# A change to a kernel

A Trainium2 kernel in raw Bass. Each change is traced through the code before it is run; then its result is given, and at the end why.

## The inputs

From the reference program:

~~~python
D_MODEL = 1024
BATCH = 1
SEQ = 512
DEPTH = 1
LRU_WIDTH = 512
LRU_BLOCKS = 8
LRU_BLOCK_DIM = LRU_WIDTH // LRU_BLOCKS
LRU_CONV = 4
LRU_C = 8.0
N_HEADS = 8
HEAD_DIM = 64
ATT_WIDTH = N_HEADS * HEAD_DIM
MIX_WIDTH = LRU_WIDTH + ATT_WIDTH
IN_WIDTH = 2 * LRU_WIDTH + 3 * ATT_WIDTH
MOBA_BLOCK = 256
MOBA_TOPK = 3
Q_CHUNK = 32
D_FF = 3072
FFN_CONV = 3
PLE_DIM = 256
EPS = 1e-6
NEG = -1e30
kernel_name = "hymba_rglru_moba_convffn_ple"
_drawn_inputs = setup_inputs
def setup_inputs(seed: int = 0) -> dict:
    key = jax.random.key(seed)
    ks = jax.random.split(key, 24)
    f32 = jnp.float32
    def nrm(k, shape, scale):
        return jax.random.normal(k, shape, f32) * scale
    def gain(k, shape):
        return 1.0 + 0.05 * jax.random.normal(k, shape, f32)
    u = jax.random.uniform(ks[9], (DEPTH, LRU_WIDTH), f32, 0.9, 0.999)
    a0 = u ** (1.0 / LRU_C)
    lru_lambda = jnp.log(a0) - jnp.log1p(-a0)
    return {
        "x": nrm(ks[0], (BATCH, SEQ, D_MODEL), 1.0),
        "p": nrm(ks[1], (DEPTH, BATCH, SEQ, PLE_DIM), 1.0),
        "ln_mix": gain(ks[2], (DEPTH, D_MODEL)),
        "w_in": nrm(ks[3], (DEPTH, D_MODEL, IN_WIDTH), D_MODEL ** -0.5),
        "conv_w": nrm(ks[4], (DEPTH, LRU_CONV, LRU_WIDTH), LRU_CONV ** -0.5),
        "conv_b": nrm(ks[5], (DEPTH, LRU_WIDTH), 0.01),
        "gate_a_w": nrm(ks[6], (DEPTH, LRU_BLOCKS, LRU_BLOCK_DIM, LRU_BLOCK_DIM), LRU_BLOCK_DIM ** -0.5),
        "gate_a_b": nrm(ks[7], (DEPTH, LRU_WIDTH), 0.01),
        "gate_x_w": nrm(ks[8], (DEPTH, LRU_BLOCKS, LRU_BLOCK_DIM, LRU_BLOCK_DIM), LRU_BLOCK_DIM ** -0.5),
        "gate_x_b": nrm(ks[10], (DEPTH, LRU_WIDTH), 0.01),
        "lru_lambda": lru_lambda,
        "q_gain": gain(ks[11], (DEPTH, HEAD_DIM)),
        "k_gain": gain(ks[12], (DEPTH, HEAD_DIM)),
        "w_out": nrm(ks[13], (DEPTH, MIX_WIDTH, D_MODEL), MIX_WIDTH ** -0.5),
        "ln_ffn": gain(ks[14], (DEPTH, D_MODEL)),
        "w_up": nrm(ks[15], (DEPTH, D_MODEL, 2 * D_FF), D_MODEL ** -0.5),
        "ffn_conv_w": nrm(ks[16], (DEPTH, FFN_CONV, D_FF), FFN_CONV ** -0.5),
        "ffn_conv_b": nrm(ks[17], (DEPTH, D_FF), 0.01),
        "w_down": nrm(ks[18], (DEPTH, D_FF, D_MODEL), D_FF ** -0.5),
        "ln_ple": gain(ks[19], (DEPTH, D_MODEL)),
        "w_ple_gate": nrm(ks[20], (DEPTH, D_MODEL, D_MODEL), D_MODEL ** -0.5),
        "w_ple_proj": nrm(ks[21], (DEPTH, PLE_DIM, D_MODEL), PLE_DIM ** -0.5),
    }
def setup_inputs(seed=0):
    import zlib
    import numpy as np
    out = dict(_drawn_inputs(seed))
    spreads = {}
    factors = {'gate_a_b': 64.0,
     'gate_x_b': 60.922,
     'q_gain': 6.474,
     'k_gain': 7.162,
     'ffn_conv_b': 8.0,
     'ln_ple': 7.356,
     'conv_b': 2.798}
    for name, (base, spread) in spreads.items():
        noise = np.random.default_rng([zlib.crc32(name.encode()), seed]).standard_normal(out[name].shape)
        drawn = base * np.exp(spread * noise) if base else spread * noise
        out[name] = __import__('jax').numpy.asarray(drawn.astype(out[name].dtype))
    for name, factor in factors.items():
        out[name] = (out[name] * factor).astype(out[name].dtype)
    return out
~~~

## The kernel

This version passes the check below. Parts that the changes do not touch are left out, as marked.

~~~python
from contextlib import ExitStack
import concourse.bass as bass
from concourse import mybir
F32 = mybir.dt.float32
F32R = mybir.dt.float32r
I32 = mybir.dt.int32
ALU = mybir.AluOpType
ACT = mybir.ActivationFunctionType
AX = mybir.AxisListType
P = 128
T = 512
TT = T // P
D = 1024
KD = D // P
LRU = 512
LT = LRU // P
HEADS = 8
DH = 64
PAIRS = HEADS // 2
FF = 3072
FT = FF // P
PLE = 256
EPS = 1e-6
NEG = -1e30
RING = 4
CW = 1024
KB = 1024
C_XL = 0
C_GL = C_XL + LT
C_Q = C_GL + LT
C_K = C_Q + 4
C_V = C_K + 4
C_OL = C_V + 4
C_OA = C_OL + 4
C_UP = C_OA + 4
C_DN = C_UP + 2 * FT
C_PP = C_DN + 3 * KD
C_PG = C_PP + 2
N_CHUNKS = C_PG + 8
V_LN_MIX, V_CONV_W, V_CONV_B, V_BA, V_BX, V_LAM = 0, 8, 24, 28, 32, 36
V_LN_FFN, V_LN_PLE, V_QG, V_KG, NA = 40, 48, 56, 57, 58
V_FCW, V_FCB, NB = 58, 58 + 3 * FT, 4 * FT
NV = NA + NB
SCORES = ([((0, 3, 4, 0), (1, 3, 5, 0)), ((0, 1, 6, 0),)],
          [((0, 2, 4, 0), (1, 2, 5, 0)), ((0, 0, 4, 384), (1, 0, 5, 384)), ((1, 1, 6, 0),)])
STEPS = 2 * PAIRS
V_ORDER = (3, 0, 1, 2)
TURNED = [(0, 0, 512, (0,)), (512, 1, 512, (1, 3)), (1024, 2, 256, (2,))]
PV_BANK = 7
TEND = 0
FILL_BANK = [3, 7, 3, 3, 3, 3, 3, 3]
OA_BANK = [3, 4, 5, 6, 0, 1, 2, 7]
S_OFF = {3: 0, 2: 512, 0: 896, 1: 1024}
PT_OFF = {0: 0, 1: 512, 3: 896, 2: 1024}
S_COLS = 1280
def slope(h):
    return 2.0 ** (-8.0 * (h + 1) / HEADS)
def build(nc, x, x_t, p_t, lead_in, weights, vectors, gates, out):
    with ExitStack() as ctx:
        arena = 203 * KB
        base = [nc.sbuf_base + 31 & ~31]
        def at(name, shape, offset, dt=F32):
            return nc.alloc_sbuf_tensor_at(name, shape, dt, offset=base[0] + offset)
        def sem(name):
            return ctx.enter_context(nc.semaphore(name))
# ... lines 66 to 69 left out
        uhi = at("uhi", [P, KD, T], 64 * KB, F32R)
        ulo = at("ulo", [P, KD, T], 80 * KB, F32R)
        BIG = 96 * KB
# ... lines 73 to 85 left out
        qkThi = [at("qThi", [P, PAIRS, T], BIG + 76 * KB, F32R), at("kThi", [P, PAIRS, T], BIG + 84 * KB, F32R)]
        qkTlo = [at("qTlo", [P, PAIRS, T], 207 * KB, F32R), at("kTlo", [P, PAIRS, T], BIG, F32R)]
# ... lines 88 to 97 left out
        TMP = 192 * KB
# ... lines 99 to 112 left out
        lead = at("lead", [P, KD + 2 * P], TMP + 6 * KB)
        junk = [at("junk0", [P, D], TMP + 2 * KB), at("junk1", [P, D], 207 * KB)]
        ptok = at("ptok", [P, 2, T], 207 * KB)
        pThi = at("pThi", [P, 2, T], 211 * KB, F32R)
        pTlo = at("pTlo", [P, 2, T], 215 * KB, F32R)
        ss1, rstd1 = (small[:, 4 * i:4 * i + 4] for i in range(2))
        z4, az4, e4, w4, s4, q4, h4 = (small[:, 16 + 4 * i:20 + 4 * i] for i in range(7))
        lam4 = vec[:, V_LAM:V_LAM + LT]
        spe4 = at("spe4", [P, LT], C0 + 2304)
        hb8 = at("hb8", [P, 2 * LT], C0 + 2336)
        assert C0 + 2400 + 160 <= 207 * KB and base[0] + 219 * KB <= nc.sbuf_usable_end
        def parts(st):
            return [part for group in SCORES[st % 2] for part in group]
        def parts_upto(st):
            return sum(len(parts(i)) for i in range(st))
        bank = [ctx.enter_context(nc.psum_tensor(f"bank{i}", [P, 512], F32)) for i in range(8)]
        mbank = [bank[i] for i in (3, 4, 0, 1, 2, 5, 6, 7)]
        slab_in = [sem(f"slab_in{k}") for k in range(KD)]
        raw_in = [sem(f"raw_in{s}") for s in range(RING)]
        w_hi, w_lo = sem("w_hi"), sem("w_lo")
        chunk_done = sem("chunk_done")
        x_in = [sem(f"x_in{j}") for j in range(TT)]
        vec_in, gw_in, p_in = sem("vec_in"), sem("gw_in"), sem("p_in")
        half_in = [sem(f"half_in{k}") for k in range(KD + 1)]
        half_hi, half_lo, xl_done = sem("half_hi"), sem("half_lo"), sem("xl_done")
        ident_ok, dist_ok, pool_step = sem("ident_ok"), sem("dist_ok"), sem("pool_step")
        sp_step, sp_ok = sem("sp_step"), sem("sp_ok")
        exp_lam, exp_ok_lru, row_sq = sem("exp_lam"), sem("exp_ok_lru"), sem("row_sq")
        u_hi, u_lo = sem("u_hi"), sem("u_lo")
        ss_step, ms_ok, std_ok, rstd_ok = sem("ss_step"), sem("ms_ok"), sem("std_ok"), sem("rstd_ok")
        diag_ok, bc_done, rbc_ok = sem("diag_ok"), sem("bc_done"), sem("rbc_ok")
        lx_ok = sem("lx_ok")
        xs_ok, tap_ok, conv_step, gs_ok, gelu_ok = (sem(n) for n in ("xs_ok", "tap_ok", "conv_step", "gs_ok", "gelu_ok"))
        gw_hi, gw_lo, xc_hi, xc_lo = sem("gw_hi"), sem("gw_lo"), sem("xc_hi"), sem("xc_lo")
        gates_done, r_ok, i_ok, tanh_ok, sqrt_ok = (sem(n) for n in ("gates_done", "r_ok", "i_ok", "tanh_ok", "sqrt_ok"))
        den_ok, lru_step, y_ok, y_hi, y_lo = (sem(n) for n in ("den_ok", "lru_step", "y_ok", "y_hi", "y_lo"))
        sq_ok, red_ok, qk_step, qk_ms, qk_std, qk_norm_ok = (
            sem(n) for n in ("sq_ok", "red_ok", "qk_step", "qk_ms", "qk_std", "qk_norm_ok"))
        qk_t, qkT_hi, qkT_lo = sem("qk_t"), sem("qkT_hi"), sem("qkT_lo")
        v_hi, v_lo, qg_ok = sem("v_hi"), sem("v_lo"), sem("qg_ok")
        s_done, logit_ok, exp_ok, rinv_ok, prob_ok, top_ok = (
            sem(n) for n in ("s_done", "logit_ok", "exp_ok", "rinv_ok", "prob_ok", "top_ok"))
        pt_done, prT_hi, prT_lo, pv_done = (sem(n) for n in ("pt_done", "prT_hi", "prT_lo", "pv_done"))
        pv_moved, att_ok, att_hi, att_lo = (sem(n) for n in ("pv_moved", "att_ok", "att_hi", "att_lo"))
        half_done = sem("half_done")
        part_ok = sem("part_ok")
        res_add = sem("res_add")
        sqr, acc_ok, sos_done = sem("sqr"), sem("acc_ok"), sem("sos_done")
        g_out, f_tap, f_conv, f_gelu, v_out, f_prod, act_hi, act_lo = (
            sem(n) for n in ("g_out", "f_tap", "f_conv", "f_gelu", "v_out", "f_prod", "act_hi", "act_lo"))
        p_hi, p_lo, pp_done, pp_ok = (sem(n) for n in ("p_hi", "p_lo", "pp_done", "pp_ok"))
        last_done = sem("last_done")
# ... lines 165 to 167 left out
        def _(sp):
            def load(c, s):
                if isinstance(c, int) and c < 2 * RING:
                    sp.wait_ge(half_lo, 2 * (c - RING) + 3)
                else:
                    sp.wait_ge(w_lo, c - (2 * RING - 1))
                sp.dma_start(raw[s][:, :], weights[bass.ds(c * P, P), :]).then_inc(raw_in[s], 16)
            def load_slab(k):
                sp.dma_start(res[:, k, :], x_t[:, k, :]).then_inc(slab_in[k], 16)
            def load_x(j):
                sp.dma_start(xtok[:, j, :], x[j * P:(j + 1) * P, :]).then_inc(x_in[j], 16)
            def load_half(k):
                half_cols = slice((k % 2) * LRU, (k % 2 + 1) * LRU)
                sp.dma_start(raw[k // 2][:, half_cols], weights[(k // 2) * P:(k // 2 + 1) * P, half_cols]).then_inc(half_in[k], 16)
# ... lines 182 to 219 left out
            for half in range(2):
                c = slice(half * (T // 2), (half + 1) * (T // 2))
                sp.wait_ge(fin_ok, KD + half)
                sp.dma_start(out[:, KD - 1, c], fin[:, KD - 1, c]).then_inc(out_done, 16)
            sp.wait_ge(out_done, 16 * (KD + 1))
        @block.gpsimd
        def _(pool):
            nc.gpsimd.memset(ident[:, :], 0.0).then_inc(pool_step, 1)
            pool.wait_ge(pool_step, 1)
            nc.gpsimd.affine_select(out=ident[:, :], in_=ident[:, :], compare_op=ALU.not_equal, fill=1.0, base=0,
                                    pattern=[[-1, P]], channel_multiplier=1).then_inc(ident_ok, 1)
            nc.gpsimd.memset(ones[:, :], 1.0).then_inc(ident_ok, 1)
            nc.gpsimd.iota(iota[:, :], pattern=[[1, T]], base=-(T - P), channel_multiplier=-1).then_inc(pool_step, 1)
            pool.wait_ge(pool_step, 2)
            nc.gpsimd.tensor_copy(dist[:, :], iota[:, :]).then_inc(pool_step, 1)
            pool.wait_ge(pool_step, 3)
            nc.gpsimd.affine_select(out=dist[:, :], in_=dist[:, :], compare_op=ALU.is_ge, fill=NEG, base=T - P,
                                    pattern=[[-1, T]], channel_multiplier=1).then_inc(dist_ok, 1)
            def lo_part(c, s):
                pool.wait_ge(w_hi, c - (RING - 1))
                nc.gpsimd.tensor_tensor(wlo[s][:, 0:CW // 2], raw[s][:, 0:CW // 2], whi[s][:, 0:CW // 2].bitcast(F32), ALU.subtract)
                nc.gpsimd.tensor_tensor(wlo[s][:, CW // 2:CW], raw[s][:, CW // 2:CW], whi[s][:, CW // 2:CW].bitcast(F32),
                                        ALU.subtract).then_inc(w_lo, 1)
            for n in range(KD + 1):
                k = max(n - 1, 0)
                w = slice(n * 2 * P, (n + 1) * 2 * P) if n < 2 else slice((k % 2) * LRU, (k % 2 + 1) * LRU)
                pool.wait_ge(half_hi, n + 1)
                nc.gpsimd.tensor_tensor(wlo[k // 2][:, w], raw[k // 2][:, w] if n else lead[:, KD:KD + 2 * P],
                                        whi[k // 2][:, w].bitcast(F32), ALU.subtract).then_inc(half_lo, 1)
            for c in range(RING, 2 * RING):
                lo_part(c, c % RING)
            pool.wait_ge(gw_hi, 1)
            nc.gpsimd.tensor_tensor(gwlo[:, :, :, :], gw[:, :, :, :], gwhi[:, :, :, :].bitcast(F32), ALU.subtract).then_inc(gw_lo, 1)
            with pool.Fori(2, C_OA // RING) as i:
                for s in range(RING):
                    lo_part(s + i * RING, s)
            def att_split(pair):
                pool.wait_ge(att_ok, 2 * pair + 2)
                pool.wait_ge(att_hi, pair + 1)
                nc.gpsimd.tensor_tensor(mixlo[:, LT + pair, :], tmp[:, 3, :], mixhi[:, LT + pair, :].bitcast(F32),
                                        ALU.subtract).then_inc(att_lo, 1)
            def both_parts(c, s):
                pool.wait_ge(raw_in[s], 16 * (c // RING))
                pool.wait_ge(chunk_done, c - (RING - 1))
                nc.gpsimd.tensor_copy(whi[s][:, :], raw[s][:, :]).then_inc(w_hi, 1)
                lo_part(c, s)
            both_parts(C_OA, 0)
            both_parts(C_OA + 1, 1)
            att_split(0)
            both_parts(C_OA + 2, 2)
            att_split(1)
            both_parts(C_OA + 3, 3)
            att_split(2)
            with pool.Fori(C_UP // RING, N_CHUNKS // RING) as i:
                for s in range(RING):
                    lo_part(s + i * RING, s)
            for c in range(N_CHUNKS // RING * RING, N_CHUNKS):
                lo_part(c, c % RING)
        @block.scalar
        def _(act):
            act.dma_start(lead[:, :], lead_in[:, :]).then_inc(half_in[0], 16)
            def hi_part(c, s, use_done=True):
                act.wait_ge(raw_in[s], (c - s) * (16 // RING) if not isinstance(c, int) else 16 * (c // RING))
                if use_done:
                    act.wait_ge(chunk_done, c - (RING - 1))
                nc.scalar.activation(whi[s][:, :], raw[s][:, :], ACT.Copy).then_inc(w_hi, 1)
            def square_x(j):
                act.wait_ge(x_in[j], 16)
                if j:
                    act.wait_ge(row_sq, j - 1)
                nc.scalar.activation(junk[0][:, :], xtok[:, j, :], ACT.Square, accum_out=ss1[:, j:j + 1]).then_inc(row_sq, 1)
            def norm_x(c):
                act.wait_ge(slab_in[c], 16)
                nc.scalar.activation(uhi[:, c, :], res[:, c, :], ACT.Copy,
                                     scale=lead[:, c:c + 1]).then_inc(u_hi, 1)
            def hi_half(k):
                h = slice((k % 2) * LRU, (k % 2 + 1) * LRU)
                act.wait_ge(half_in[k], 16)
                nc.scalar.activation(whi[k // 2][:, h], raw[k // 2][:, h], ACT.Copy).then_inc(half_hi, 1)
# ... lines 299 to 303 left out
            for k in range(1, KD):
                norm_x(k)
                hi_half(k)
                if k == 4:
                    act.wait_ge(sp_step, 1)
                    nc.scalar.activation(e4, az4, ACT.Exp, scale=-1.0).then_inc(exp_lam, 1)
                    square_x(0)
            square_x(2)
# ... lines 312 to 320 left out
            def tap(m):
                act.wait_ge(xs_ok, m + 1)
                nc.scalar.activation(bank[m][:, :], lq[:, m, :], ACT.Identity,
                                     bias=vec[:, V_CONV_B + m:V_CONV_B + m + 1],
                                     scale=vec[:, V_CONV_W + 3 * LT + m:V_CONV_W + 3 * LT + m + 1]).then_inc(tap_ok, 1)
            def keep_conv(m):
                act.wait_ge(conv_step, 3 * (m + 1))
                if m < 2:
                    nc.scalar.activation(xchi[:, m, :], bank[m][:, :], ACT.Copy).then_inc(xc_hi, 1)
                nc.scalar.activation(lx[:, m, :], bank[m][:, :], ACT.Copy).then_inc(lx_ok, 1)
            def hi_conv(m):
                act.wait_ge(lx_ok, m + 1)
                act.wait_ge(gates_done, m - 1)
                nc.scalar.activation(xchi[:, m % 2, :], lx[:, m, :], ACT.Copy).then_inc(xc_hi, 1)
# ... lines 335 to 353 left out
            for m in range(LT):
# ... lines 355 to 361 left out
                act.wait_ge(conv_step, 3 * (m + 1))
                nc.scalar.activation(lq[:, m, :], lt[:, m, :], ACT.Exp, bias=spe4[:, m:m + 1], scale=spe4[:, m:m + 1]).then_inc(exp_ok_lru, 1)
                act.wait_ge(exp_ok_lru, m + 1)
                nc.scalar.activation(lt[:, m, :], lt[:, m, :], ACT.Tanh, bias=sp4[:, m:m + 1], scale=sp4[:, m:m + 1]).then_inc(tanh_ok, 1)
                hi_part(12 + m, m)
            def qk_squares(w):
                act.wait_ge(rstd_ok, 1)
                act.wait_ge(chunk_done, C_Q + 4 * (w + 1))
                for j in range(TT):
                    if w:
                        act.wait_ge(red_ok, j + 1)
                    nc.scalar.activation(tmp[:, j, :], bank[4 * w + j][:, :], ACT.Square, scale=rstd1[:, j:j + 1]).then_inc(sq_ok, 1)
            def qk_sqrt(w):
                act.wait_ge(qk_ms, w + 1)
                nc.scalar.activation(ssq[:, w, :], ssq[:, w, :], ACT.Sqrt).then_inc(qk_std, 1)
            def qk_turned(w):
                if w == 0:
                    act.wait_ge(qg_ok, HEADS)
                for r in range(PAIRS):
                    act.wait_ge(qk_t, PAIRS * w + r + 1)
                    gain = qg4[:, r:r + 1] if w == 0 else vec[:, V_KG:V_KG + 1]
                    nc.scalar.activation(qkThi[w][:, r, :], bank[4 * w + r][:, :], ACT.Copy, scale=gain).then_inc(qkT_hi, 1)
            qk_squares(0)
            for m in range(LT):
                act.wait_ge(den_ok, m + 1)
                nc.scalar.activation(lt[:, m, :], lt[:, m, :], ACT.Sqrt, scale=0.25).then_inc(sqrt_ok, 1)
            qk_sqrt(0)
            hi_part(16, 0)
            hi_part(17, 1)
            qk_turned(0)
            hi_part(18, 2)
            hi_part(19, 3)
            qk_squares(1)
            qk_sqrt(1)
            for m in range(LT):
                act.wait_ge(y_ok, m + 1)
                nc.scalar.activation(mixhi[:, m, :], lq[:, m, :], ACT.Copy).then_inc(y_hi, 1)
            hi_part(20, 0)
            hi_part(21, 1)
            qk_turned(1)
            hi_part(22, 2)
            hi_part(23, 3)
            def exps(st):
                for n, (e, i, _, _) in enumerate(parts(st)):
                    v = prob[(2 * (st // 2) + e) % 4][:, S_OFF[i]:S_OFF[i] + (i + 1) * P]
                    act.wait_ge(logit_ok, parts_upto(st) + n + 1)
                    nc.scalar.activation(v, v, ACT.Exp, bias=sm[:, st % 2, n:n + 1], scale=-1.0,
                                         accum_out=sm[:, st % 2, 10 + n:11 + n]).then_inc(exp_ok, 1)
            def top_scale(st):
                act.wait_ge(rinv_ok, st + 1)
                for n, (e, i, _, _) in enumerate(parts(st)):
                    if i >= TT - 2:
                        v = prob[(2 * (st // 2) + e) % 4][:, S_OFF[i]:S_OFF[i] + (i + 1) * P]
                        nc.scalar.activation(v, v, ACT.Copy, scale=sm[:, st % 2, 15 + n:16 + n]).then_inc(top_ok, 1)
            act.wait_ge(chunk_done, C_V + 4)
            for j in V_ORDER:
                nc.scalar.activation(vs[:, j, :, 0:DH], bank[j][:, :].rearrange("p (h d) -> p h d", d=DH), ACT.Copy,
                                     scale=rstd1[:, j:j + 1]).then_inc(v_hi, 1)
            def move_values(h):
                act.wait_ge(pv_done, h + 1)
                if h:
                    act.wait_ge(att_ok, h)
                to, of = DH * (h % 2), DH * (1 - h % 2)
                nc.scalar.activation(tmp[to:to + DH, 2, :], bank[PV_BANK][of:of + DH, :], ACT.Copy).then_inc(pv_moved, 1)
            def hi_att(pair):
                act.wait_ge(att_ok, 2 * pair + 2)
                nc.scalar.activation(mixhi[:, LT + pair, :], tmp[:, 3, :], ACT.Copy).then_inc(att_hi, 1)
            exps(0)
            top_scale(0)
            exps(1)
            top_scale(1)
            for h in range(HEADS):
                for part, (c0, b, w, _) in enumerate(TURNED):
                    act.wait_ge(pt_done, 3 * h + part + 1)
                    if h >= 2 and part == 0:
                        act.wait_ge(pv_done, h - 1)
                    nc.scalar.activation(prThi[h % 2][:, c0:c0 + w], bank[b][:, 0:w], ACT.Copy).then_inc(prT_hi, 1)
                if h:
                    move_values(h - 1)
# ... lines 441 to 448 left out
            def norm_hi(m):
                act.wait_ge(res_add, m + 1)
                nc.scalar.activation(uhi[:, m, :], res[:, m, :], ACT.Copy,
                                     scale=vec[:, m + V_LN_FFN:m + V_LN_FFN + 1]).then_inc(u_hi, 1)
            def square(m):
                if m >= 4:
                    act.wait_ge(acc_ok, m - 3)
                nc.scalar.activation(tmp[:, m % 4, :], res[:, m, :], ACT.Square).then_inc(sqr, 1)
# ... lines 457 to 501 left out
            def keep_pp(n):
                for t in range(TT):
                    if t < TT - 1:
                        act.wait_ge(pp_done, 3 * n + t + 1)
                    else:
                        act.wait_ge(chunk_done, C_PP + n + 1)
                    nc.scalar.activation(pp[:, 4 * n + t, :], mbank[4 * n + t][:, :], ACT.Copy).then_inc(pp_ok, 1)
            def sigmoid(n, m, c):
                act.wait_ge(gate_ok, n + 1)
                nc.scalar.activation(sg[:, m, c], sg[:, m, c], ACT.Sigmoid).then_inc(sig_ok, 1)
# ... lines 512 to 524 left out
        def _(dve):
            V = nc.vector
            def split_u(m, n, gain):
                dve.wait_ge(u_hi, n + 1)
                V.scalar_tensor_tensor(ulo[:, m, :], res[:, m, :],
                                       lead[:, m:m + 1] if gain == V_LN_MIX else vec[:, m + gain:m + gain + 1], uhi[:, m, :].bitcast(F32),
                                       ALU.mult, ALU.subtract).then_inc(u_lo, 1)
# ... lines 532 to 542 left out
            def step(ins):
                ins.then_inc(sp_step, 1)
                steps[0] += 1
                dve.wait_ge(sp_step, steps[0])
# ... lines 547 to 572 left out
            def conv(m):
                dve.wait_ge(tap_ok, m + 1)
                for k in range(1, 4):
                    w = V_CONV_W + (3 - k) * LT + m
                    V.scalar_tensor_tensor(bank[m][:, k:T], lq[:, m, 0:T - k], vec[:, w:w + 1], bank[m][:, k:T],
                                           ALU.mult, ALU.add).then_inc(conv_step, 1)
                    dve.wait_ge(conv_step, 3 * m + k)
            def scale_x(m):
                if m < LT - 1:
                    dve.wait_ge(xl_done, m + 1)
                else:
                    dve.wait_ge(chunk_done, LT)
                V.tensor_tensor(lq[:, m, :], bank[m][:, :], rbc[:, :], ALU.mult).then_inc(xs_ok, 1)
            def lo_conv(m):
                dve.wait_ge(xc_hi, m + 1)
                if m < 2:
                    dve.wait_ge(lx_ok, m + 1)
                V.tensor_tensor(xclo[:, m % 2, :], bank[m][:, :] if m < 2 else lx[:, m, :], xchi[:, m % 2, :].bitcast(F32),
                                ALU.subtract).then_inc(xc_lo, 1)
            def scale_g(m):
                dve.wait_ge(chunk_done, C_GL + m + 1)
                V.tensor_tensor(lg[:, m, :], bank[4 + m][:, :], rbc[:, :], ALU.mult).then_inc(gs_ok, 1)
# ... lines 595 to 610 left out
            def lru_next(ins):
                ins.then_inc(lru_step, 1)
                n_step[0] += 1
                dve.wait_ge(lru_step, n_step[0])
            def den(m):
                dve.wait_ge(i_ok, m + 1)
                dve.wait_ge(lx_ok, m + 1)
                lru_next(V.scalar_tensor_tensor(li[:, m, :], li[:, m, :], 1.0, lx[:, m, :], ALU.add, ALU.mult))
                dve.wait_ge(tanh_ok, m + 1)
                V.scalar_tensor_tensor(lx[:, m, :], lq[:, m, :], 1.0, lt[:, m, :], ALU.add, ALU.mult).then_inc(den_ok, 1)
                dve.wait_ge(den_ok, m + 1)
                lru_next(V.tensor_scalar(lx[:, m, :], lx[:, m, :], -1.0, 1.0, ALU.mult, ALU.add))
            def scan(m):
                dve.wait_ge(sqrt_ok, m + 1)
                lru_next(V.scalar_tensor_tensor(lt[:, m, :], lq[:, m, :], 1.0, lt[:, m, :], ALU.add, ALU.mult))
                lru_next(V.memset(lt[:, m, 0:1], 0.5))
                lru_next(V.tensor_tensor(li[:, m, :], li[:, m, :], lt[:, m, :], ALU.mult))
                lru_next(V.tensor_tensor_scan(lt[:, m, :], lx[:, m, :], li[:, m, :], 0.0, ALU.mult, ALU.add))
                dve.wait_ge(gelu_ok, m + 1)
                V.tensor_tensor(lq[:, m, :], lt[:, m, :], lg[:, m, :], ALU.mult).then_inc(y_ok, 1)
            def y_split(m):
                dve.wait_ge(y_hi, m + 1)
                V.tensor_tensor(mixlo[:, m, :], lq[:, m, :], mixhi[:, m, :].bitcast(F32), ALU.subtract).then_inc(y_lo, 1)
            def qk_sums(w):
                for j in range(TT):
                    dve.wait_ge(sq_ok, TT * w + j + 1)
                    V.tensor_reduce(ssq[:, w, j * HEADS:(j + 1) * HEADS], tmp[:, j, :].rearrange("p (h d) -> p h d", d=DH),
                                    AX.X, ALU.add).then_inc(red_ok, 1)
                dve.wait_ge(red_ok, TT * (w + 1))
                V.tensor_scalar(ssq[:, w, :], ssq[:, w, :], 1.0 / DH, EPS, ALU.mult, ALU.add).then_inc(qk_ms, 1)
            def qk_scale(w):
                dve.wait_ge(qk_std, w + 1)
                V.reciprocal(ssq[:, w, :], ssq[:, w, :]).then_inc(qk_step, 1)
                dve.wait_ge(qk_step, 2 * w + 1)
                v = ssq[:, w, :].rearrange("p (j h) -> p j h", h=HEADS)
                V.tensor_tensor(v, v, rstd1.unsqueeze(2).to_broadcast([P, TT, HEADS]), ALU.mult).then_inc(qk_step, 1)
                dve.wait_ge(qk_step, 2 * w + 2)
                for j in range(TT):
                    r = ssq[:, w, j * HEADS:(j + 1) * HEADS].unsqueeze(2).to_broadcast([P, HEADS, DH])
                    V.tensor_tensor(qk_tok[w][:, j, :].rearrange("p (h d) -> p h d", d=DH),
                                    bank[4 * w + j][:, :].rearrange("p (h d) -> p h d", d=DH), r, ALU.mult).then_inc(qk_norm_ok, 1)
            def qk_split(w):
                for r in range(PAIRS):
                    dve.wait_ge(qkT_hi, PAIRS * w + r + 1)
                    gain = qg4[:, r:r + 1] if w == 0 else vec[:, V_KG:V_KG + 1]
                    V.scalar_tensor_tensor(qkTlo[w][:, r, :], bank[4 * w + r][:, :], gain,
                                           qkThi[w][:, r, :].bitcast(F32), ALU.mult, ALU.subtract).then_inc(qkT_lo, 1)
# ... lines 658 to 678 left out
            def logits(st):
                if st == 0:
                    dve.wait_ge(dist_ok, 1)
                    dve.wait_ge(qk_norm_ok, 2 * TT)
                    dve.wait_ge(qk_t, 2 * PAIRS)
                p = st // 2
                dve.wait_ge(s_done, st + 1)
                if p >= 2:
                    dve.wait_ge(pt_done, 3 * (2 * p - 2))
                for n, (e, i, b, c0) in enumerate(parts(st)):
                    w = (i + 1) * P
                    V.tensor_tensor_reduce(prob[(2 * p + e) % 4][:, S_OFF[i]:S_OFF[i] + w], bank[b][:, c0:c0 + w],
                                           dist[:, (TT - 1 - i) * P:T], -slope(2 * p + e), -3.0 * NEG, ALU.add, ALU.min,
                                           sm[:, st % 2, n:n + 1]).then_inc(logit_ok, 1)
            def normalise(st):
                dve.wait_ge(exp_ok, parts_upto(st + 1))
                k = len(parts(st))
                V.reciprocal(sm[:, st % 2, 15:15 + k], sm[:, st % 2, 10:10 + k]).then_inc(rinv_ok, 1)
                dve.wait_ge(rinv_ok, st + 1)
                for n, (e, i, _, _) in enumerate(parts(st)):
                    if i >= TT - 2:
                        continue
                    v = prob[(2 * (st // 2) + e) % 4][:, S_OFF[i]:S_OFF[i] + (i + 1) * P]
                    V.tensor_scalar(v, v, sm[:, st % 2, 15 + n:16 + n], None, ALU.mult).then_inc(prob_ok, 1)
            def add_lru(m):
                if m % 2:
                    dve.wait_ge(chunk_done, C_OL + m // 2 + 1)
                else:
                    dve.wait_ge(half_done, m // 2 + 1)
                V.tensor_tensor(res[:, m, :], res[:, m, :], bank[FILL_BANK[m]][:, :], ALU.add).then_inc(part_ok, 1)
            def v_split(n):
                j = V_ORDER[n]
                dve.wait_ge(v_hi, n + 1)
                V.scalar_tensor_tensor(vs[:, j, :, DH:2 * DH], bank[j][:, :].rearrange("p (h d) -> p h d", d=DH), rstd1[:, j:j + 1],
                                       vs[:, j, :, 0:DH].bitcast(F32), ALU.mult, ALU.subtract).then_inc(v_lo, 1)
            v_split(0)
            logits(0)
            for n in range(1, TT):
                v_split(n)
            add_lru(0)
            normalise(0)
            logits(1)
            add_lru(1)
            normalise(1)
            def att_split(pair):
                dve.wait_ge(att_ok, 2 * pair + 2)
                dve.wait_ge(att_hi, pair + 1)
                V.tensor_tensor(mixlo[:, LT + pair, :], tmp[:, 3, :], mixhi[:, LT + pair, :].bitcast(F32),
                                ALU.subtract).then_inc(att_lo, 1)
            def add_values(h):
                dve.wait_ge(pv_moved, h + 1)
                if h % 2 == 0 and h:
                    dve.wait_ge(att_lo, h // 2)
                r = slice(DH * (h % 2), DH * (h % 2 + 1))
                V.tensor_tensor(tmp[r, 3, :], bank[PV_BANK][r, :], tmp[r, 2, :], ALU.add).then_inc(att_ok, 1)
            for h in range(HEADS):
# ... lines 735 to 738 left out
                for part, (c0, b, w, _) in enumerate(TURNED):
                    dve.wait_ge(prT_hi, 3 * h + part + 1)
                    V.tensor_tensor(prTlo[h % 2][:, c0:c0 + w], bank[b][:, 0:w], prThi[h % 2][:, c0:c0 + w].bitcast(F32),
                                    ALU.subtract).then_inc(prT_lo, 1)
# ... lines 743 to 748 left out
            def add_square(m):
                dve.wait_ge(sqr, m + 1)
                if m == 0:
                    V.tensor_copy(acc[:, :], tmp[:, 0, :]).then_inc(acc_ok, 1)
                else:
                    dve.wait_ge(acc_ok, m)
                    V.tensor_tensor(acc[:, :], acc[:, :], tmp[:, m % 4, :], ALU.add).then_inc(acc_ok, 1)
            dve.wait_ge(part_ok, KD)
            for s in range(4):
                dve.wait_ge(chunk_done, C_OA + s + 1)
                for m in (2 * s, 2 * s + 1):
                    V.tensor_tensor(res[:, m, :], res[:, m, :], bank[OA_BANK[m]][:, :], ALU.add).then_inc(res_add, 1)
# ... lines 761 to 795 left out
            def down(i, m):
                dve.wait_ge(chunk_done, i * 12 + (C_DN + 3 * m + 3))
                V.tensor_tensor(res[:, i * 4 + m, :], res[:, i * 4 + m, :], mbank[4 + m][:, :], ALU.add).then_inc(res_add, 1)
                dve.wait_ge(u_hi, i * 4 + (2 * KD + m + 1))
                V.scalar_tensor_tensor(ulo[:, i * 4 + m, :], res[:, i * 4 + m, :], vec[:, bass.ds(i * 4 + (V_LN_PLE + m), 1)],
                                       uhi[:, i * 4 + m, :].bitcast(F32), ALU.mult, ALU.subtract).then_inc(u_lo, 1)
                dve.wait_ge(sqr, i * 4 + (KD + m + 1))
                dve.wait_ge(acc_ok, i * 4 + (KD + m))
                V.tensor_tensor(acc[:, :], acc[:, :], tmp[:, 2 + m % 2, :], ALU.add).then_inc(acc_ok, 1)
# ... lines 805 to 818 left out
            def finish(n, m, c, source):
                V.tensor_tensor(sg[:, m, c], source, rbc[:, c], ALU.mult).then_inc(gate_ok, 1)
                dve.wait_ge(pp_ok, m + 1)
                dve.wait_ge(sig_ok, n + 1)
                V.tensor_tensor(sg[:, m, c], sg[:, m, c], pp[:, m, c], ALU.mult).then_inc(mul_ok, 1)
                dve.wait_ge(mul_ok, n + 1)
                V.tensor_tensor(fin[:, m, c], sg[:, m, c], res[:, m, c], ALU.add).then_inc(fin_ok, 1)
# ... lines 826 to 832 left out
        def _(pe):
            mm = nc.tensor.matmul
            def three(o, ahi, alo, bhi, blo, start, stop):
                mm(o, ahi, bhi, start=start, stop=False)
                mm(o, ahi, blo, start=False, stop=False)
                return mm(o, alo, bhi, start=False, stop=stop)
            def channels(c, s, o, vhi, vlo, k0, n_k, start, stop, w0=0, done=True, before=None):
                pe.wait_ge(w_lo, c - (RING - 1))
                for k in range(n_k):
                    if before:
                        before(k)
                    w = slice((w0 + k) * P, (w0 + k + 1) * P)
                    last = three(o, whi[s][:, w], wlo[s][:, w], vhi[:, k0 + k, :], vlo[:, k0 + k, :],
                                 start and k == 0, stop and k == n_k - 1)
                if done:
                    last.then_inc(chunk_done, 1)
            def tokens(c, s, o, vhi, vlo, k0, start, stop, rows=None):
                pe.wait_ge(w_lo, c - (RING - 1))
                for j in range(TT):
                    for k in range(2):
                        t, w = slice(j * P, (j + 1) * P), slice(k * T, (k + 1) * T)
                        last = three(o[j][:, :], vhi[:, k0 + k, t], vlo[:, k0 + k, t], whi[s][:, w], wlo[s][:, w],
                                     start and k == 0, stop and k == 1)
                    if j == TT - 1:
                        last.then_inc(chunk_done, 1)
                    elif rows:
                        last.then_inc(rows, 1)
# ... lines 860 to 878 left out
            def x_lru_last(m):
                for k in (KD - 2, KD - 1):
                    if m == 0:
                        pe.wait_ge(u_lo, k + 1)
                        pe.wait_ge(half_lo, k + 2)
                    w = slice((k % 2) * LRU + m * P, (k % 2) * LRU + (m + 1) * P)
                    last = three(bank[m][:, :], whi[3][:, w], wlo[3][:, w], uhi[:, k, :], ulo[:, k, :], False, k == KD - 1)
                last.then_inc(xl_done if m < LT - 1 else chunk_done, 1)
            def row_scale():
                pe.wait_ge(ident_ok, 2)
                pe.wait_ge(diag_ok, TT)
                mm(bank[7][:, :], ones[:, :], tmp[:, 3, :], start=True, stop=True).then_inc(bc_done, 1)
            pe.wait_ge(ident_ok, 1)
            for n in range(14):
# ... lines 893 to 895 left out
            for m in range(LT):
                x_lru_last(m)
            before = {0: lambda k: row_scale() if k == 4 else None, 3: lambda k: pe.wait_ge(rbc_ok, 1) if k == 0 else None}
            for m in range(LT):
                channels(C_GL + m, m, bank[4 + m][:, :], uhi, ulo, 0, KD, True, True, before=before.get(m))
            pe.wait_ge(gw_lo, 1)
            for s in range(4):
# ... lines 903 to 906 left out
                for g in range(2):
                    last = three(bank[4 + 2 * (s % 2) + g][:, :], gwhi[:, g, s, :], gwlo[:, g, s, :],
                                 xchi[:, s % 2, :], xclo[:, s % 2, :], True, True)
                last.then_inc(gates_done, 1)
                if s == 0:
                    pe.wait_ge(lx_ok, LT)
                    pe.wait_ge(xc_lo, 2)
                tokens(C_Q + s, s, bank[0:4], uhi, ulo, 2 * s, s == 0, s == 3)
            def turn(w):
                pe.wait_ge(qk_norm_ok, TT * (w + 1))
                for r in range(PAIRS):
                    for j in range(TT):
                        last = nc.tensor.transpose(bank[4 * w + r][:, j * P:(j + 1) * P],
                                                   qk_tok[w][:, j, r * P:(r + 1) * P], ident[:, :])
                    last.then_inc(qk_t, 1)
            pe.wait_ge(i_ok, LT)
            for s in range(4):
                tokens(C_K + s, s, bank[4:8], uhi, ulo, 2 * s, s == 0, s == 3)
                if s == 2:
                    turn(0)
            pe.wait_ge(qkT_lo, PAIRS)
            for s in range(4):
                tokens(C_V + s, s, bank[0:4], uhi, ulo, 2 * s, s == 0, s == 3)
                if s == 2:
                    turn(1)
            def scores(st):
                p = st // 2
                if st:
                    pe.wait_ge(logit_ok, parts_upto(st))
                    pe.wait_ge(qkT_lo, PAIRS + p + 1)
                for group in SCORES[st % 2]:
                    for term in range(3):
                        for e, i, b, c0 in group:
                            if st == 0 and term == 0:
                                pe.wait_ge(qkT_lo, PAIRS + b - 3)
                            r, w = slice(DH * e, DH * (e + 1)), (i + 1) * P
                            q = (qkThi, qkTlo, qkThi)[term][0][r, p, i * P:w]
                            k = (qkThi, qkThi, qkTlo)[term][1][r, p, 0:w]
                            last = mm(bank[b][:, c0:c0 + w], q, k, start=term == 0, stop=term == 2)
                last.then_inc(s_done, 1)
            def turn_probs(h):
                pe.wait_ge(prob_ok, 4 * (h // 2 + 1))
                pe.wait_ge(top_ok, 4 * (h // 2 + 1))
                if h:
                    pe.wait_ge(prT_lo, 3 * h)
                for c0, b, _, key_tiles in TURNED:
                    for kt in key_tiles:
                        for i in range(kt, TT):
                            src = prob[h % 4][:, S_OFF[i] + kt * P:S_OFF[i] + (kt + 1) * P]
                            at_ = PT_OFF[kt] - c0 + (i - kt) * P
                            last = nc.tensor.transpose(bank[b][:, at_:at_ + P], src, ident[:, :])
                    last.then_inc(pt_done, 1)
            def values(h):
                pe.wait_ge(prT_lo, 3 * (h + 1))
                if h:
                    pe.wait_ge(att_ok, h)
                else:
                    pe.wait_ge(part_ok, 2)
                for kt in range(TT):
                    w = T - kt * P
                    v = vs[:, kt, h, :]
                    for n, src in enumerate((prThi[h % 2], prTlo[h % 2])):
                        last = mm(bank[PV_BANK][:, kt * P:T], v, src[:, PT_OFF[kt]:PT_OFF[kt] + w],
                                  start=kt == 0 and n == 0, stop=kt == TT - 1 and n == 1)
                last.then_inc(pv_done, 1)
            def out_lru(h):
                c, s = C_OL + h // 2, h // 2
                pe.wait_ge(w_lo, c - (RING - 1))
                pe.wait_ge(y_lo, LT)
                pe.wait_ge(v_lo, 1)
                if h == 1:
                    pe.wait_ge(qkT_lo, 2 * PAIRS)
                if h >= 2:
                    pe.wait_ge(part_ok, h if h > 2 else 1)
                for k in range(LT):
                    w = slice(k * 2 * P + (h % 2) * P, k * 2 * P + (h % 2 + 1) * P)
                    last = three(bank[FILL_BANK[h]][:, :], whi[s][:, w], wlo[s][:, w], mixhi[:, k, :], mixlo[:, k, :],
                                 k == 0, k == LT - 1)
                last.then_inc((half_done, chunk_done)[h % 2], 1)
            def out_att(s, tiles):
                pe.wait_ge(w_lo, C_OA + s - (RING - 1))
                for k, half in sorted(((k, half) for k in tiles for half in range(2)), key=lambda o: (o[0] // 2, o[1])):
                    if k == 0 and (s, half) in ((0, 0), (0, 1), (2, 0), (3, 0)):
                        pe.wait_ge(*{(0, 0): (part_ok, KD), (0, 1): (logit_ok, 4 * HEADS), (2, 0): (prT_lo, 3 * HEADS),
                                     (3, 0): (att_ok, HEADS)}[s, half])
                    pe.wait_ge(att_lo, k + 1)
                    w = slice(k * 2 * P + half * P, k * 2 * P + (half + 1) * P)
                    last = three(bank[OA_BANK[2 * s + half]][:, :], whi[s][:, w], wlo[s][:, w],
                                 mixhi[:, LT + k, :], mixlo[:, LT + k, :], k == 0, k == PAIRS - 1)
                if tiles[-1] == PAIRS - 1:
                    last.then_inc(chunk_done, 1)
            for st in range(3):
                scores(st)
                out_lru(st)
            pe.wait_ge(v_lo, TT)
            for h in range(HEADS):
                turn_probs(h)
# ... lines 1004 to 1031 left out
            def channel_sum(k):
                if k == 2:
                    pe.wait_ge(acc_ok, KD)
                    mm(mbank[7][:, :], ones[:, :], acc[:, :], start=True, stop=True).then_inc(sos_done, 1)
# ... lines 1036 to 1057 left out
            def project(n):
                s = (C_PP + n) % RING
                pe.wait_ge(w_lo, C_PP + n - (RING - 1))
                for t in range(TT):
                    if n:
                        pe.wait_ge(res_add, 2 * KD - 3 + t)
                    for k in range(2):
                        w = slice(k * T + t * P, k * T + (t + 1) * P)
                        last = three(mbank[4 * n + t][:, :], whi[s][:, w], wlo[s][:, w], pThi[:, k, :], pTlo[:, k, :],
                                     k == 0, k == 1)
                    last.then_inc(pp_done if t < TT - 1 else chunk_done, 1)
# ... lines 1069 to 1072 left out
            def gate_first(k):
                pe.wait_ge(u_lo, 2 * KD + k + 1)
            def channel_sum_3(k):
                if k == 0:
                    pe.wait_ge(acc_ok, 2 * KD)
                    pe.wait_ge(pp_ok, KD)
                    mm(mbank[7][:, :], ones[:, :], acc[:, :], start=True, stop=True).then_inc(sos_done, 1)
# ... lines 1080 to 1095 left out
def kernel(**inputs):
# ... lines 1097 to 1101 left out
    def chunk(w, r0, nk, c0, width):
        return w[r0:r0 + nk * P, c0:c0 + width].reshape(nk, P, width).transpose(1, 0, 2).reshape(P, nk * width)
    def columns(v):
        return v.reshape(-1, P).T
# ... lines 1106 to 1127 left out
    for name, v in packed.items():
        v = np.ascontiguousarray(v)
        arrays[f"in_{name}"] = v
        args.append(nc.dram_tensor(f"in_{name}", list(v.shape), mybir.dt.from_np(v.dtype), kind="ExternalInput").ap())
    out = nc.dram_tensor("out", [P, KD, T], F32, kind="ExternalOutput").ap()
# ... lines 1133 to 1136 left out
~~~

## The check

Each version is built for the chip and then run in the instruction-level simulator with its race detector on. The run must end, and the outputs must be finite and agree with the reference within bounds. A version can fail by a data race, a semaphore race, a deadlock, NaN or inf, wrong values, a read of memory that it has not written, or a refusal by the build. The simulator fills memory that was never written with NaN and refuses most reads of bytes that still belong to an earlier tile. The race detector takes semaphore waits and drains, with what follows from them, as order. Queue order serves between TensorE's matmuls and transposes, except in the row-tile case below; on another engine it does not order a compute instruction's write after an earlier compute instruction's read, whatever the distance. It also counts as data races, when nothing orders them, two engines on one PSUM bank and 32-partition quadrant, reads included; two matmuls from different row tiles of one tiling mode into one bank and quadrant; and two Pool instructions in which different Q7 cores both read or both write the same 16 partitions, the cores being counted from each operand's start partition. A wait on an engine's compute instruction covers its earlier compute instructions. Most reads of SBUF or PSUM bytes last written under another tensor's name are refused, padding included.

## Change 1, to the kernel above

~~~diff
--- before.py
+++ after.py
@@ -41,14 +41,23 @@
 V_LN_FFN, V_LN_PLE, V_QG, V_KG, NA = 40, 48, 56, 57, 58
 V_FCW, V_FCB, NB = 58, 58 + 3 * FT, 4 * FT
 NV = NA + NB
-SCORES = ([((0, 3, 4, 0), (1, 3, 5, 0)), ((0, 1, 6, 0),)],
-          [((0, 2, 4, 0), (1, 2, 5, 0)), ((0, 0, 4, 384), (1, 0, 5, 384)), ((1, 1, 6, 0),)])
+SCORES = [((e, 3, 4, 0), (1 - e, 2, 5, 0), (1 - e, 1, 6, P), (e, 0, 6, 0)) for e in range(2)]
+def score_order():
+    halves = (((3, 4, 0), (0, 6, 0)), ((1, 6, P), (2, 5, 0)))
+    order = []
+    for half, tiles in enumerate(halves):
+        start = 0
+        for i, b, c0 in tiles:
+            for term in range(3):
+                order.append((start, half, term, i, b, c0))
+                start += (i + 1) * P
+    return [step[1:] for step in sorted(order)]
 STEPS = 2 * PAIRS
-V_ORDER = (3, 0, 1, 2)
+V_ORDER = (0, 1, 2, 3)
 TURNED = [(0, 0, 512, (0,)), (512, 1, 512, (1, 3)), (1024, 2, 256, (2,))]
 PV_BANK = 7
 TEND = 0
-FILL_BANK = [3, 7, 3, 3, 3, 3, 3, 3]
+FILL_BANK = [0, 7, 3, 3, 3, 3, 3, 3]
 OA_BANK = [3, 4, 5, 6, 0, 1, 2, 7]
 S_OFF = {3: 0, 2: 512, 0: 896, 1: 1024}
 PT_OFF = {0: 0, 1: 512, 3: 896, 2: 1024}
@@ -122,7 +131,7 @@
         hb8 = at("hb8", [P, 2 * LT], C0 + 2336)
         assert C0 + 2400 + 160 <= 207 * KB and base[0] + 219 * KB <= nc.sbuf_usable_end
         def parts(st):
-            return [part for group in SCORES[st % 2] for part in group]
+            return SCORES[st % 2]
         def parts_upto(st):
             return sum(len(parts(i)) for i in range(st))
         bank = [ctx.enter_context(nc.psum_tensor(f"bank{i}", [P, 512], F32)) for i in range(8)]
@@ -149,7 +158,7 @@
         sq_ok, red_ok, qk_step, qk_ms, qk_std, qk_norm_ok = (
             sem(n) for n in ("sq_ok", "red_ok", "qk_step", "qk_ms", "qk_std", "qk_norm_ok"))
         qk_t, qkT_hi, qkT_lo = sem("qk_t"), sem("qkT_hi"), sem("qkT_lo")
-        v_hi, v_lo, qg_ok = sem("v_hi"), sem("v_lo"), sem("qg_ok")
+        v_rows, s_mid, v_hi, v_lo, qg_ok = sem("v_rows"), sem("s_mid"), sem("v_hi"), sem("v_lo"), sem("qg_ok")
         s_done, logit_ok, exp_ok, rinv_ok, prob_ok, top_ok = (
             sem(n) for n in ("s_done", "logit_ok", "exp_ok", "rinv_ok", "prob_ok", "top_ok"))
         pt_done, prT_hi, prT_lo, pv_done = (sem(n) for n in ("pt_done", "prT_hi", "prT_lo", "pv_done"))
@@ -263,11 +272,15 @@
                 pool.wait_ge(chunk_done, c - (RING - 1))
                 nc.gpsimd.tensor_copy(whi[s][:, :], raw[s][:, :]).then_inc(w_hi, 1)
                 lo_part(c, s)
+            pool.wait_ge(prob_ok, 4)
             both_parts(C_OA, 0)
+            pool.wait_ge(prob_ok, 6)
             both_parts(C_OA + 1, 1)
             att_split(0)
+            pool.wait_ge(prob_ok, 10)
             both_parts(C_OA + 2, 2)
             att_split(1)
+            pool.wait_ge(prob_ok, 14)
             both_parts(C_OA + 3, 3)
             att_split(2)
             with pool.Fori(C_UP // RING, N_CHUNKS // RING) as i:
@@ -400,7 +413,8 @@
             hi_part(21, 1)
             qk_turned(1)
             hi_part(22, 2)
-            hi_part(23, 3)
+            act.wait_ge(sp_ok, 3)
+            nc.scalar.activation(e4, az4, ACT.Exp, scale=-1.0)
             def exps(st):
                 for n, (e, i, _, _) in enumerate(parts(st)):
                     v = prob[(2 * (st // 2) + e) % 4][:, S_OFF[i]:S_OFF[i] + (i + 1) * P]
@@ -413,10 +427,14 @@
                     if i >= TT - 2:
                         v = prob[(2 * (st // 2) + e) % 4][:, S_OFF[i]:S_OFF[i] + (i + 1) * P]
                         nc.scalar.activation(v, v, ACT.Copy, scale=sm[:, st % 2, 15 + n:16 + n]).then_inc(top_ok, 1)
-            act.wait_ge(chunk_done, C_V + 4)
-            for j in V_ORDER:
+            for n, j in enumerate(V_ORDER):
+                if n < TT - 1:
+                    act.wait_ge(v_rows, n + 1)
+                else:
+                    act.wait_ge(chunk_done, C_V + 4)
                 nc.scalar.activation(vs[:, j, :, 0:DH], bank[j][:, :].rearrange("p (h d) -> p h d", d=DH), ACT.Copy,
                                      scale=rstd1[:, j:j + 1]).then_inc(v_hi, 1)
+            hi_part(23, 3)
             def move_values(h):
                 act.wait_ge(pv_done, h + 1)
                 if h:
@@ -711,10 +729,10 @@
                 dve.wait_ge(v_hi, n + 1)
                 V.scalar_tensor_tensor(vs[:, j, :, DH:2 * DH], bank[j][:, :].rearrange("p (h d) -> p h d", d=DH), rstd1[:, j:j + 1],
                                        vs[:, j, :, 0:DH].bitcast(F32), ALU.mult, ALU.subtract).then_inc(v_lo, 1)
-            v_split(0)
+            for n in range(TT - 1):
+                v_split(n)
             logits(0)
-            for n in range(1, TT):
-                v_split(n)
+            v_split(TT - 1)
             add_lru(0)
             normalise(0)
             logits(1)
@@ -926,7 +944,7 @@
                     turn(0)
             pe.wait_ge(qkT_lo, PAIRS)
             for s in range(4):
-                tokens(C_V + s, s, bank[0:4], uhi, ulo, 2 * s, s == 0, s == 3)
+                tokens(C_V + s, s, bank[0:4], uhi, ulo, 2 * s, s == 0, s == 3, rows=v_rows if s == 3 else None)
                 if s == 2:
                     turn(1)
             def scores(st):
@@ -934,21 +952,26 @@
                 if st:
                     pe.wait_ge(logit_ok, parts_upto(st))
                     pe.wait_ge(qkT_lo, PAIRS + p + 1)
-                for group in SCORES[st % 2]:
-                    for term in range(3):
-                        for e, i, b, c0 in group:
-                            if st == 0 and term == 0:
-                                pe.wait_ge(qkT_lo, PAIRS + b - 3)
-                            r, w = slice(DH * e, DH * (e + 1)), (i + 1) * P
-                            q = (qkThi, qkTlo, qkThi)[term][0][r, p, i * P:w]
-                            k = (qkThi, qkThi, qkTlo)[term][1][r, p, 0:w]
-                            last = mm(bank[b][:, c0:c0 + w], q, k, start=term == 0, stop=term == 2)
+                for half, term, i, b, c0 in score_order():
+                    if st == 0 and term == 0:
+                        pe.wait_ge(qkT_lo, PAIRS + b - 3)
+                    e = half if st % 2 == 0 else 1 - half
+                    r, w = slice(DH * e, DH * (e + 1)), (i + 1) * P
+                    q = (qkThi, qkTlo, qkThi)[term][0][r, p, i * P:w]
+                    k = (qkThi, qkThi, qkTlo)[term][1][r, p, 0:w]
+                    if i == 0 and term == 0:
+                        pe.wait_ge(s_mid, st + 1)
+                    last = mm(bank[b][:, c0:c0 + w], q, k, start=term == 0, stop=term == 2)
+                    if i == 1 and term == 2:
+                        last.then_inc(s_mid, 1)
                 last.then_inc(s_done, 1)
             def turn_probs(h):
                 pe.wait_ge(prob_ok, 4 * (h // 2 + 1))
                 pe.wait_ge(top_ok, 4 * (h // 2 + 1))
                 if h:
                     pe.wait_ge(prT_lo, 3 * h)
+                else:
+                    pe.wait_ge(part_ok, 1)
                 for c0, b, _, key_tiles in TURNED:
                     for kt in key_tiles:
                         for i in range(kt, TT):
@@ -973,11 +996,14 @@
                 c, s = C_OL + h // 2, h // 2
                 pe.wait_ge(w_lo, c - (RING - 1))
                 pe.wait_ge(y_lo, LT)
-                pe.wait_ge(v_lo, 1)
-                if h == 1:
+                if h == 0:
+                    pe.wait_ge(v_lo, 1)
+                elif h == 1:
                     pe.wait_ge(qkT_lo, 2 * PAIRS)
-                if h >= 2:
-                    pe.wait_ge(part_ok, h if h > 2 else 1)
+                elif h == 2:
+                    pe.wait_ge(v_lo, TT)
+                else:
+                    pe.wait_ge(part_ok, h)
                 for k in range(LT):
                     w = slice(k * 2 * P + (h % 2) * P, k * 2 * P + (h % 2 + 1) * P)
                     last = three(bank[FILL_BANK[h]][:, :], whi[s][:, w], wlo[s][:, w], mixhi[:, k, :], mixlo[:, k, :],
~~~

### Trace

1. Hunks in diff order.
- `SCORES`, `score_order`: each step st gets four parts, banks 4, 5, 6; bank 6 holds i=1 at column 128 and i=0 at column 0.
- `V_ORDER` becomes (0,1,2,3); `FILL_BANK[0]` goes from 3 to 0.
- `parts` returns `SCORES[st % 2]`.
- New semaphores `v_rows`, `s_mid`.
- Pool: waits on `prob_ok` 4, 6, 10, 14 before `both_parts` of chunks 24 to 27.
- ACT: `hi_part(23, 3)` moves behind the V copies; an extra Exp on `e4` behind `sp_ok` 3; the V copies wait `v_rows` 1, 2, 3, then `chunk_done` 20.
- DVE: `v_split` 0..2 precede `logits(0)`, and `v_split(3)` follows it.
- PE: `rows=v_rows` at s=3 of V; a new score loop; `turn_probs(0)` waits `part_ok` 1; new waits in `out_lru`.

2. Score order, run by hand.
- Half 0 has i=3 at starts 0, 512, 1024, then i=0 at 1536, 1664, 1792. Half 1 has i=1 at 0, 256, 512, then i=2 at 768, 1152, 1536.
- Sorted: i3t0, i1t0, i1t1, i3t1, i1t2, i2t0, i3t2, i2t1, i0t0, i2t2, i0t1, i0t2.
- Each tile's terms stay 0, 1, 2, so `start` comes first and `stop` last. The final one is i0t2, which carries `s_done`; a wait on it covers the earlier matmuls.

3. Does bank 6 take two row tiles at once?
- In an even step i=1 has e=1 (rows 64..127) and i=0 has e=0 (rows 0..63). Queue order does not serve there.
- i1t2 is fifth and does `then_inc(s_mid, 1)`. i0t0 is ninth, behind `pe.wait_ge(s_mid, st + 1)`. At st=0 the count needed is 1, at st=3 it is 4, at st=7 it is 8, with one increment per step.
- The increment precedes the wait on the same queue, so there is no self-deadlock, and lower counts cannot satisfy it.
- Columns 128..383 and 0..127 are disjoint. The Trainium skill's PSUM page says a `first_mm` clears the whole bank's bits but not its data; i=1 has finished all three terms by then, so its sum stands.
- Banks 4 and 5 each take one row tile per step. The row tile of bank 4 changes from st to st+1, behind `logit_ok` parts_upto(st+1), which follows `s_done`.

4. Are the parts consistent with the ACT and DVE lists?
- Even: (0,3,4,0), (1,2,5,0), (1,1,6,128), (0,0,6,0). The loop's e is `half` in even steps: i3 and i0 have e=0, i1 and i2 have e=1. Odd steps flip both.
- Head 2p gets tiles 3, 0 in the even step and 2, 1 in the odd one; head 2p+1 gets the rest. All four tiles of each head are covered once.
- Total parts: 8 × 4 = 32, equal to `4 * HEADS` in `out_att`.
- `prob_ok` counts i=0 and i=1, two per step; `top_ok` counts i=2 and i=3, two per step. Per pair each gives 4, as `turn_probs` asks.
- `sm` uses n up to 3, so columns 10..13 and 15..18, inside the former range of five parts. The reciprocal reads only columns 10..13, all written by `exps`.

5. Is the reuse of `sm` and `prob` ordered?
- logits(st+2) follows normalise(st), which waited on all `exp_ok` of st.
- Column 15+n at st+2 is written after exps(st+2), which ACT runs after top_scale(st) and after `logit_ok` increments that follow DVE's own reads in normalise(st). The round trip orders both.
- The `prob` ring wait `3 * (2 * p - 2)` counts heads turned and does not depend on the parts.

6. First score writes against turn(1).
- turn(1) writes banks 4..7. `qkT_lo` reaches PAIRS+r+1 when DVE has read bank 4+r. The loop asks 5 for bank 4, 7 for bank 6, 6 for bank 5.
- i0t0 asks 7 again. Pair 0 is the first of each split, so its operands are ready. Closed by `PAIRS + b - 3`.

7. V rows.
- At s=3 `tokens` increments `rows` after j=0, 1, 2 and `chunk_done` after j=3. Banks 0..3 are complete in that order, and `V_ORDER` now matches.
- ACT reads bank 0 while PE writes bank 1: different banks. v_split(n) waits `v_hi` n+1, so DVE and ACT are on different banks too.
- Could writing `vs` earlier strike live data? Its address is left out. `v_rows` 1 still follows turn(1) on PE, with its `qk_norm_ok` 8 chain; only the s=3 matmuls of later rows are newly unordered, and they read `uhi`, `ulo`, `whi`, `wlo`. `uhi` and `ulo` sit at 64..96 KB with their own names. No printed line shows an overlap.

8. Fill banks.
- out_lru(0) writes bank 0, read by v_split(0). `v_lo` 1 covers it, and ACT's read precedes through `v_hi`.
- out_lru(1) writes bank 7 behind `qkT_lo` 8. out_lru(2) is the first fill of bank 3, read by v_split(3); `v_lo` 4 covers it. From h=3 `part_ok` h frees the previous fill.
- turn_probs(0) writes bank 0, which add_lru(0) reads; the new `part_ok` 1 covers that. Banks 1 and 2 are behind `v_lo` TT. values(0) keeps `part_ok` 2 for bank 7.

9. Does DVE's new order deadlock?
- logits(0) needs `s_done` 1, and scores(0) needs only `qkT_lo`. scores(1) needs `logit_ok` 4. v_split(3) then needs only ACT's fourth copy.
- add_lru(0) needs `half_done` 1, from out_lru(0) behind `w_lo` 17, `y_lo` 4, `v_lo` 1. normalise(0) needs exps(0).
- out_lru(2) needs `v_lo` 4, reached before add_lru(0). No cycle.

10. The moved `hi_part(23, 3)`.
- `w_hi` counts chunk c at c-3, so Pool's lo_part(23) waits for 20, this very instruction. It needs `chunk_done` 20, which ACT's fourth V copy also needed. exps(0) follows it. out_lru(0) needs chunk 20 only, so nothing ahead of it needs chunk 23.
- Pool's own `w_hi` for chunk 24 comes after lo_part(23), so the counts stay unambiguous.

11. Do the Pool waits close a cycle?
- add_values(2), (4), (6) wait `att_lo` 1, 2, 3 from Pool, now behind `prob_ok` 6, 10, 14.
- values(2) needs turn_probs(2), hence `prob_ok` 8; values(4) needs 12; values(6) needs 16. So each Pool wait is met by work that already precedes that add_values.
- The first, 4, needs normalise(1), which needs no chunk from 24 on. out_att waits for `att_lo` anyway. Part of the head loop is left out, but these dependencies hold in any order that could run before.

12. The extra Exp.
- It writes `e4`, four columns, from `az4`, both written earlier. DVE read `e4` after `exp_lam`; for the `sp_ok` wait itself to order the write after that read, `sp_ok` 3 must come after the read, and the count must be reachable.
- The increments of `sp_ok` are in left-out lines, so neither can be counted. The operands are legal for ScalarE, the value rewritten is the same expression with scale -1.0, and no printed later line reads `e4`.

13. Weighing.
No printed line shows a fault. The riskiest new access is i=0 into bank 6 from the other row tile, closed by `pe.wait_ge(s_mid, st + 1)`. What remains open is the unseen count of `sp_ok` and the unseen address of `vs`. The forecast is a pass; if one of those fails, a hang or a data race is likeliest.

Verdict before the run: it passes the check (chance of passing: 85 in 100).

### Result

The version passed the check. It also gave the right result on a Trainium2 chip.

## Why change 1 passed

A near version failed with a data race:

~~~text
PsumBankConflict: PSUM bank conflict (core 0): PE WRITE(bank6) and the earlier PE WRITE(bank6) both use PSUM bank 6, partitions 0-31, and nothing orders them: the earlier instruction is PE instruction #556 and engine PE is only synchronized with PE instructions through #523. PSUM collision: two Tensor Engine matmuls from different row tiles (stationary operands at SBUF partitions 64 and 0, tiling mode 64x128) write the same PSUM bank quadrant (partitions 0-127 and 0-127) without ordering. The PE array runs different row tiles of one tiling mode concurrently; on trn2 this is NRT error 1004 (PSUM_COLLISION) at 4 or more fp32 columns per matmul and silently wrong sums at 1-2 columns.
[cut]
~~~

From that version to this one:

~~~diff
--- before.py
+++ after.py
@@ -159,5 +159,5 @@
             sem(n) for n in ("sq_ok", "red_ok", "qk_step", "qk_ms", "qk_std", "qk_norm_ok"))
         qk_t, qkT_hi, qkT_lo = sem("qk_t"), sem("qkT_hi"), sem("qkT_lo")
-        v_rows, v_hi, v_lo, qg_ok = sem("v_rows"), sem("v_hi"), sem("v_lo"), sem("qg_ok")
+        v_rows, s_mid, v_hi, v_lo, qg_ok = sem("v_rows"), sem("s_mid"), sem("v_hi"), sem("v_lo"), sem("qg_ok")
         s_done, logit_ok, exp_ok, rinv_ok, prob_ok, top_ok = (
             sem(n) for n in ("s_done", "logit_ok", "exp_ok", "rinv_ok", "prob_ok", "top_ok"))
@@ -960,5 +960,9 @@
                     q = (qkThi, qkTlo, qkThi)[term][0][r, p, i * P:w]
                     k = (qkThi, qkThi, qkTlo)[term][1][r, p, 0:w]
+                    if i == 0 and term == 0:
+                        pe.wait_ge(s_mid, st + 1)
                     last = mm(bank[b][:, c0:c0 + w], q, k, start=term == 0, stop=term == 2)
+                    if i == 1 and term == 2:
+                        last.then_inc(s_mid, 1)
                 last.then_inc(s_done, 1)
             def turn_probs(h):
~~~

The place most easily broken is bank 6. `SCORES` puts i=1 at column 128 and i=0 at column 0 of it, and the two always have different e: in even steps i=1 reads partitions 64 to 127 and i=0 reads 0 to 63, and odd steps swap them. Queue order on TensorE does not serve across row tiles; that rule is in the check, and the PSUM page says two row tiles of one tiling mode must not write one bank and quadrant at once.

Within a step, i=1's last term is fifth and i=0's first is ninth. `last.then_inc(s_mid, 1)` on the fifth and `pe.wait_ge(s_mid, st + 1)` before the ninth turn issue order into completion order. Each step adds one increment, so the count is exact. Between steps, `pe.wait_ge(logit_ok, parts_upto(st))` does this.

The near version differs by the `s_mid` declaration, wait and increment alone. Its message names two PE writes to bank6, stationary operands at SBUF partitions 64 and 0, tiling mode 64x128; likely these are an i=1 and an i=0 matmul of one step. In the kernel before the change, i=1 was alone in bank 6 in each step, so only the `logit_ok` wait was needed.

The passing version also gave the right result on the chip; the near version on a chip is not run.

The trace in hindsight. The forecast was right. Step 3 decided it: it found two row tiles in bank 6 and closed them with `s_mid`, which the near version's message confirms.

Step 9 is false in "scores(0) needs only `qkT_lo`": it also waits for `s_mid` 1, which its own fifth matmul supplies, as step 3 had shown. No cycle results.

Step 12 could not count `sp_ok`, and its claim that DVE read `e4` lies in left-out lines. Step 7 left the address of `vs` open. Steps 5 and 11 rest partly on the left-out head loop. The pass settles these for this version: the `sp_ok` wait ends, and no race on `e4` or `vs` was reported.

To carry over. When a change packs matmuls of one tiling mode with stationary operands at different start partitions into one PSUM bank and quadrant, look for a semaphore wait or a drain between the last matmul of one row tile and the first of the other, because TensorE queue order does not order different row tiles of one tiling mode there.
